# A change to a kernel

A Trainium2 kernel in raw Bass for eight cores. Each change is traced through the code before it is run; then its result is given, and at the end why.

## The inputs

From the reference program:

~~~python
D_MODEL = 2048
BATCH = 16
SEQ = 256
DEPTH = 1
DEC_BATCH = 4
DEC_SEQ = 4096
PAST_LEN = 512
GRID_W = 64
HEAD_DIM = 128
N_Q_HEADS = 8
N_KV_HEADS = 2
Q_PER_KV = N_Q_HEADS // N_KV_HEADS
ATTN_WIDTH = N_Q_HEADS * HEAD_DIM
KV_WIDTH = N_KV_HEADS * HEAD_DIM
POOL_WINDOWS = (2, 4, 8, 16)
N_POOL_GROUPS = len(POOL_WINDOWS)
POOL_WIDTH = D_MODEL - ATTN_WIDTH
POOL_GROUP_WIDTH = POOL_WIDTH // N_POOL_GROUPS
MIX_WIDTH = ATTN_WIDTH + POOL_WIDTH
IN_WIDTH = ATTN_WIDTH + 2 * KV_WIDTH + POOL_WIDTH
D_FF = 4 * D_MODEL
Q_BLOCK = 128
ROPE_THETA = 10000.0
ROPE_QUARTER = HEAD_DIM // 4
EPS = 1e-6
N_MOD = 6
DEEPNORM_ALPHA = (2.0 * DEPTH) ** 0.25
DEEPNORM_BETA = (8.0 * DEPTH) ** -0.25
def setup_inputs(seed: int = 0) -> dict:
    key = jax.random.key(seed)
    ks = jax.random.split(key, 24)
    f32 = jnp.float32
    nrm = lambda k, s: jax.random.normal(k, s, f32)
    return {
        "x_prompt": nrm(ks[0], (BATCH, SEQ, D_MODEL)),
        "x_sample": nrm(ks[1], (DEC_BATCH, DEC_SEQ, D_MODEL)),
        "cache_k": nrm(ks[2], (DEC_BATCH, DEPTH, PAST_LEN, N_KV_HEADS, HEAD_DIM)),
        "cache_v": nrm(ks[3], (DEC_BATCH, DEPTH, PAST_LEN, N_KV_HEADS, HEAD_DIM)),
        "c": nrm(ks[4], (DEC_BATCH, D_MODEL)),
        "c_ctx": nrm(ks[5], (D_MODEL,)),
        "w_mod": nrm(ks[6], (DEPTH, D_MODEL, N_MOD * D_MODEL)) * (0.5 * D_MODEL ** -0.5),
        "b_mod": nrm(ks[7], (DEPTH, N_MOD * D_MODEL)) * 0.02,
        "w_in": nrm(ks[8], (DEPTH, D_MODEL, IN_WIDTH)) * D_MODEL ** -0.5,
        "q_gain": 1.0 + 0.1 * nrm(ks[9], (DEPTH, HEAD_DIM)),
        "k_gain": 1.0 + 0.1 * nrm(ks[10], (DEPTH, HEAD_DIM)),
        "w_pool": nrm(ks[11], (DEPTH, N_POOL_GROUPS, POOL_GROUP_WIDTH, POOL_GROUP_WIDTH)) * POOL_GROUP_WIDTH ** -0.5,
        "pool_scale": 1.0 + 0.1 * nrm(ks[12], (DEPTH, POOL_WIDTH)),
        "w_out": nrm(ks[13], (DEPTH, MIX_WIDTH, D_MODEL)) * (MIX_WIDTH ** -0.5 * DEEPNORM_BETA),
        "ln1_g": 1.0 + 0.1 * nrm(ks[14], (DEPTH, D_MODEL)),
        "ln1_b": 0.02 * nrm(ks[15], (DEPTH, D_MODEL)),
        "w_ff1": nrm(ks[16], (DEPTH, D_MODEL, D_FF)) * D_MODEL ** -0.5,
        "w_ff2": nrm(ks[17], (DEPTH, D_FF, D_MODEL)) * (D_FF ** -0.5 * DEEPNORM_BETA),
        "ln2_g": 1.0 + 0.1 * nrm(ks[18], (DEPTH, D_MODEL)),
        "ln2_b": 0.02 * nrm(ks[19], (DEPTH, D_MODEL)),
    }
~~~

## The kernel

This version passes the check below. Parts that the changes do not touch are left out, as marked.

~~~python
import numpy as np
import concourse.bass as bass
import concourse.mybir as mybir
from concourse.bass_utils import run_bass_kernel_spmd
from contextlib import ExitStack
F32 = mybir.dt.float32
BF16 = mybir.dt.bfloat16
AF = mybir.ActivationFunctionType
ALU = mybir.AluOpType
AX = mybir.AxisListType
D = 2048
EPS = 1e-6
ALPHA = float(2.0 ** 0.25)
ATT_SCALE = float(128 ** -0.5)
EXP_ROOM = 35.0
N_CORES = 8
NW = 53200
KV, Q0, Q1, P0, P1 = range(5)
W_COL = {KV: 1024, Q0: 0, Q1: 512, P0: 1536, P1: 2048}
SEQ = [31, 0]
for _t in range(1, 15):
    SEQ += [16 + _t, _t]
SEQ += [15, 16]
N_SEQ = len(SEQ)
SLAB_ORDER = [P0, P1, KV, Q0, Q1]
def is_own(t):
    return t < 16
def has_pool(t):
    return t < 16 or t == 31 or t == 16
PG = []
# ... lines 31 to 34 left out
    PG.append(dict(kind="bias", slab=_k, ctx=True))
    for _j in range(4):
        PG.append(dict(kind="kv" if _k == KV else ("q" if _k in (Q0, Q1) else "p"), slab=_k, ctx=True, j=_j))
N_CTX = len(PG)
CTX_END = {_k: 1 + max(_n for _n, _g in enumerate(PG) if _g["slab"] == _k) for _k in SLAB_ORDER}
FIRST_G, LAST_G = {}, {}
# ... lines 41 to 43 left out
        PG.append(dict(kind="kv" if _k == KV else ("q" if _k in (Q0, Q1) else "p"), slab=_k, ctx=False, i=_i, t=_t))
    LAST_G[_i] = len(PG) - 1
N_PG = len(PG)
FOLD_N = [_n for _n, _g in enumerate(PG) if _g["kind"] == "fold"]
UN, PT = [], []
# ... lines 49 to 56 left out
N_UN = len(UN)
N_UCTX = sum(1 for _g in UN if _g["ctx"])
UNIT_K = {_g["t"]: _g["u"] for _g in UN if not _g["ctx"] and _g["kind"] == "kv"}
POOL_T = [31] + list(range(16)) + [16]
POOLS = [dict(ctx=True, j=_j) for _j in range(4)] + [dict(ctx=False, t=_t) for _t in range(16)]
# ... lines 62 to 77 left out
F_AT, F_ST = [16, 17, 18, 19], [-5, -4, 16, 17]
# ... lines 79 to 86 left out
BLK = []
# ... lines 88 to 95 left out
N_B = len(BLK)
CHUNKS = [32, 33, 34, 35] + SEQ
UNITS, U_BEG = [], []
# ... lines 99 to 103 left out
N_AU = len(UNITS)
JOBS = list(range(12)) + [16, 17, 18, 19] + [12, 13, 14, 15]
JOB_B0 = 9
TASKS = []
# ... lines 108 to 122 left out
    TASKS.append(sorted(_l, key=lambda e: e[0]))
N_JOB = len(JOBS)
X_BUF = [_j % 2 for _j in range(13)] + [2, 3, 1, 0, 2, 3, 1]
X_USE = [X_BUF[:_j].count(X_BUF[_j]) for _j in range(N_JOB)]
N_CONV1 = 8
TAIL = list(range(N_B - JOB_B0, N_JOB))
MIX_BLK = [4] * 4 + [12] * 4 + [16] * 4 + [8] * 4 + [20] * 4
F2 = N_F1
L2 = N_JOB
FRONT_AT = [(0, 3), (0, 6), (1, 4), (2, 4)]
def ln_done(l):
    return 4 * min(l, L2) + max(l - L2, 0)
class Carver:
    def __init__(self, big, base=0):
        self.big = big
        self.off = base
    def f32(self, n):
        ap = self.big[:, self.off:self.off + n]
        self.off += n
        return ap
    def bf16(self, n):
        words = (n + 1) // 2
        ap = self.big[:, self.off:self.off + words].bitcast(BF16)
        self.off += words
        return ap
def build_program():
    nc = bass.Bass("TRN2", target_bir_lowering=False)
    def din(name, shape):
        return nc.dram_tensor(name, list(shape), F32, kind="ExternalInput").ap()
    def dout(name, shape):
        return nc.dram_tensor(name, list(shape), F32, kind="ExternalOutput").ap()
# ... lines 154 to 174 left out
    ident = din("ident", [128, 128])
    ys = dout("ys", [2048, D])
    yp = dout("yp", [512, D])
    cko = dout("cko", [512, 256])
    cvo = dout("cvo", [512, 256])
    x1s = nc.dram_tensor("x1s", [2560, D], F32, kind="Internal").ap()
    wsc = nc.dram_tensor("wsc", [32 * 128, 8192], BF16, kind="Internal").ap()
    modr = nc.dram_tensor("modr", [2, 6 * D], F32, kind="Internal").ap()
    qts = nc.dram_tensor("qts", [20 * 128, 1024], BF16, kind="Internal").ap()
    mixs = nc.dram_tensor("mixs", [20 * 128, 2048], BF16, kind="Internal").ap()
    with ExitStack() as stk:
        big = stk.enter_context(nc.sbuf_tensor("big", [128, NW], F32))[:, :]
        psa = stk.enter_context(nc.psum_tensor("ps", [128, 4096], F32))[:, :]
        def sem(name):
            return stk.enter_context(nc.semaphore(name))
        def sems(*names):
            return [sem(n) for n in names]
        d_const, d_gn, d_wpl, d_b0, d_ck, d_cv, d_bands = sems("d_const", "d_gn", "d_wpl", "d_b0", "d_ck", "d_cv", "d_bands")
        d_mr0, d_m1, d_ko, d_vo, d_mix, d_g1, d_gp, d_tg = sems("d_mr0", "d_m1", "d_ko", "d_vo", "d_mix", "d_g1", "d_gp", "d_tg")
        d_w = [sem("d_w%d" % i) for i in range(5)]
        d_ms = [sem("d_ms%d" % i) for i in range(2)]
        d_x = [sem("d_x%d" % i) for i in range(2)]
        d_rope = [sem("d_rope%d" % i) for i in range(2)]
        d_qs = [sem("d_qs%d" % i) for i in range(4)]
        d_mp = [sem("d_mp%d" % i) for i in range(2)]
        d_qt = [sem("d_qt%d" % i) for i in range(3)]
        d_mx = [sem("d_mx%d" % i) for i in range(3)]
        d_xl = [sem("d_xl%d" % i) for i in range(4)]
        d_x1 = [sem("d_x1%d" % i) for i in range(4)]
        d_mh = [sem("d_mh%d" % i) for i in range(4)]
        d_br = [sem("d_br%d" % i) for i in range(2)]
        d_row = [sem("d_row%d" % i) for i in range(2)]
        d_wo = [sem("d_wo%d" % i) for i in range(4)]
        d_cv8 = [sem("d_conv%d" % i) for i in range(8)]
        d_half = [sem("d_half%d" % i) for i in range(5)]
        d_x2 = [sem("d_x2%d" % i) for i in range(4)]
        d_xf, d_xf0, d_t2, d_g2, d_m2 = sems("d_xf", "d_xf0", "d_t2", "d_g2", "d_m2")
        s_di, s_ai, s_pi = sems("s_di", "s_ai", "s_pi")
        s_wps, s_wt, s_wtp, s_wf = sems("s_wps", "s_wt", "s_wtp", "s_wf")
        s_ckt, s_cke, s_css, s_bv, s_bp = sems("s_ckt", "s_cke", "s_css", "s_bv", "s_bp")
        s_gg = sem("s_gg")
        s_cp, s_mp, s_mv, s_mt, s_mc, s_mh, s_bz = sems("s_cp", "s_mp", "s_mv", "s_mt", "s_mc", "s_mh", "s_bz")
        s_bn, s_ag, s_sq, s_rc, s_nb, s_xh, s_tr, s_uA, s_uD = sems("s_bn", "s_ag", "s_sq", "s_rc", "s_nb", "s_xh", "s_tr", "s_uA", "s_uD")
        s_pj, s_pt, s_us, s_ul, s_ur, s_rd, s_ad, s_kn, s_qr, s_qt, s_qe, s_vo, s_gt = sems(
            "s_pj", "s_pt", "s_us", "s_ul", "s_ur", "s_rd", "s_ad", "s_kn", "s_qr", "s_qt", "s_qe", "s_vo", "s_gt")
        s_bh, s_bs, s_bm, s_br, s_ws = sems("s_bh", "s_bs", "s_bm", "s_br", "s_ws")
        s_bd, s_pA, s_pD = sems("s_bd", "s_pA", "s_pD")
        s_S, s_ex, s_pv, s_pve, s_sc, s_sb, s_rs, s_nm = sems("s_S", "s_ex", "s_pv", "s_pve", "s_sc", "s_sb", "s_rs", "s_nm")
        s_om, s_og, s_oe = sems("s_om", "s_og", "s_oe")
        s_lb, s_la, s_lq, s_lr, s_ln, s_lx, s_lg, s_lo = sems("s_lb", "s_la", "s_lq", "s_lr", "s_ln", "s_lx", "s_lg", "s_lo")
        s_f1, s_rl, s_hq, s_f2, s_fg, s_fr, s_hs = sems("s_f1", "s_rl", "s_hq", "s_f2", "s_fg", "s_fr", "s_hs")
        PSB = [psa[:, b * 512:(b + 1) * 512] for b in range(8)]
        PSBb = [psa[:, b * 512:(b + 1) * 512].bitcast(BF16) for b in range(8)]
        def ps2(b0):
            return psa[:, b0 * 512:(b0 + 2) * 512]
        cvr = Carver(big)
        ident_f = cvr.f32(128)
        ident_b = cvr.bf16(128)
        ones_b = cvr.bf16(128)
        modA = cvr.f32(64)
        modB = cvr.f32(64)
        scT = cvr.bf16(32)
        scT3 = scT.rearrange("p (s k) -> p s k", k=16)
        shb = cvr.bf16(32).rearrange("p (k r) -> p k r", r=2)
        eps_t = cvr.f32(4)
        ebias = cvr.f32(4)
        sel = [cvr.f32(128) for _ in range(2)]
# ... lines 242 to 262 left out
        KT = c.bf16(36 * 256).rearrange("p (c h n) -> p c h n", h=2, n=128)
# ... lines 264 to 313 left out
        gate1 = [c.f32(D) for _ in range(2)]
# ... lines 315 to 320 left out
        rcp = c.f32(512)
# ... lines 322 to 331 left out
        def wslab(w, c0, k0=0):
            return w.rearrange("(k p) n -> p k n", p=128)[:, k0:k0 + 16, c0:c0 + 512]
        def mod_rows(k0, nk, v):
            return w_mod.rearrange("(k p) n -> p k n", p=128)[:, k0:k0 + nk, v * 2048:(v + 1) * 2048]
        def half_slot(h):
            return (h % 4, h // 4) if h < 24 else (3 * (h % 2), 6 + (h - 24) // 2)
        def scr(idx):
            return wsc[idx * 128:(idx + 1) * 128, :].rearrange("p (k n) -> p k n", n=512)
        conv = [(s, wslab(w_ff1, s * 512)) for s in range(16)]
        conv += [(16 + ds * 4 + kq, wslab(w_ff2, ds * 512, kq * 16)) for ds in range(4) for kq in range(4)]
        def hs_before(m, sl, h):
            def n(i):
                return (i + 1) // 2 if i <= 32 else 16 + (i - 32) - (i - 32) // 8
            return m * n(64) + n(2 * sl + h)
        HALF = []
# ... lines 347 to 356 left out
        def group_free(n):
            g = PG[n]
            if g["kind"] == "bias":
                return s_bs, n_bias[n] + 1
            if g["kind"] == "fold":
                return s_wf, g["w"] + 1
            if g["kind"] == "p":
                return s_pt, g["pi"] + 1
            return s_rd, g["u"] + 1
        def q_before(u):
            return sum(1 for g in UN[:u] if g["kind"] == "q")
        def tables(i):
            a = sum(2 if is_own(t) else 1 for t in SEQ[:i])
            return a + 1, a + 2
        OWN_OF = {i: sum(1 for t in SEQ[:i] if is_own(t)) for i in range(N_SEQ)}
        OWN_SEQ = [i for i in range(N_SEQ) if is_own(SEQ[i])]
        def pt_slot(g):
            return g["j"] if g["ctx"] else POOL_T.index(g["t"]) % 4
        def tile_row(p):
            return (16 + p["j"]) if p["ctx"] else p["t"]
        def pairs_end(b):
            return U_BEG[b + 1] // 2
        def pe_front(e, f, xh, tb):
            e.wait_ge(s_xh, f + 1)
            for kc in range(16):
                b = tb + kc // 8
                t = e.transpose(out=PSBb[b][:, (kc % 8) * 128:(kc % 8 + 1) * 128],
                                in_=xh[f % 2][:, kc * 128:(kc + 1) * 128], identity=ident_b)
                if kc % 8 == 7:
                    t.then_inc(s_tr, 1)
        def pe_startup(e):
# ... lines 388 to 399 left out
            e.wait_ge(s_bv, 2)
            e.matmul(PSB[5][:, 128:129], lhsT=sel[0][0:1, :], rhs=css[0:1, 9:10], start=True, stop=True).then_inc(s_bp, 1)
            e.wait_ge(s_cp, 2)
            for s in range(8):
# ... lines 404 to 410 left out
        def pe_fold_transpose(e, w):
            k, kc = P0 + w // 16, w % 16
            if kc == 0:
                e.wait_ge(d_w[k], 16)
                e.wait_ge(s_wps, 1)
                e.wait_ge(s_mv, 2)
                e.wait_ge(s_bv, 3)
            if w >= 2:
                e.wait_ge(s_wt, w - 1)
            for c in range(4):
                t = e.transpose(out=PSBb[6 + w % 2][:, c * 128:(c + 1) * 128], in_=W5[:, k, kc, c * 128:(c + 1) * 128], identity=ident_b)
            t.then_inc(s_wtp, 1)
# ... lines 423 to 464 left out
        def pe_unit_transpose(e, u):
            e.wait_ge(s_qr, u + 1)
            if u >= 1:
                e.wait_ge(s_qe, u)
            for h in range(2 if UN[u]["kind"] == "kv" else 4):
                t = e.transpose(out=PSBb[5][:, h * 128:(h + 1) * 128],
                                in_=qr[u % 2][:, h * 128:(h + 1) * 128], identity=ident_b)
            t.then_inc(s_qt, 1)
# ... lines 473 to 552 left out
        def pe_sel(e, b, hd, bank):
            e.wait_ge(s_sc, b + 1)
            e.matmul(PSB[bank], lhsT=sel[hd], rhs=sumq, start=True, stop=True).then_inc(s_sb, 1)
        def pe_mod_step(e, h, kk):
            i, z = half_slot(h)
            if kk == 0:
                e.wait_ge(d_mh[i], 16 * (z + 1))
            if h == 0 and kk == 0:
                e.wait_ge(s_cp, 4)
            for q in range(4):
                m = e.matmul(PSB[7][32 * q:32 * q + 32, :], lhsT=cpad[:, 2 * (h % 8) + kk, :], rhs=mhalf[i][:, kk, q * 512:(q + 1) * 512],
                             start=(kk == 0), stop=(kk == 1), tile_position=(0, 32 * q))
            if kk == 1:
                m.then_inc(s_mh, 1)
        def pe_job_step(e, j, ds, kc, bank):
            if ds == 0 and kc == 0:
                e.wait_ge(d_mx[j % 3], 16 * (j // 3 + 1))
            if j == 0 and kc == 0:
                e.wait_ge(d_wo[ds], 16)
            m = e.matmul(PSB[bank], lhsT=mx[j % 3][:, kc, :], rhs=wo[:, ds, kc, :], start=(kc == 0), stop=(kc == 15))
            if kc == 15:
                m.then_inc(s_om, 1)
        def task_free(kind, a):
            if kind == "mod":
                return s_mv, 3 + a
            if kind == "job":
                return s_og, 4 * a[0] + a[1] + 1
            return s_rs, 2 * a[0] + a[1] + 1
# ... lines 581 to 685 left out
        def pe_program(e):
            pe_startup(e)
            pe_pass1(e)
            held = pe_attention(e)
            pe_tail(e, held)
            pe_mlp(e)
        def act_front_root(e, f):
            mv = mvF[f % 4]
            e.wait_ge(s_ag, f + 1)
            e.activation(out=mv[:, 4:5], in_=mv[:, 1:2], func=AF.Ln, bias=eps_t[:, 0:1], scale=1.0).then_inc(s_sq, 1)
            e.wait_ge(s_sq, f + 1)
            e.activation(out=mv[:, 2:3], in_=mv[:, 4:5], func=AF.Exp, scale=-0.5).then_inc(s_rc, 1)
        def act_front_scale(e, f, x_ap, xh):
            mv = mvF[f % 4]
            e.wait_ge(s_nb, f + 1)
            if f >= 2:
                e.wait_ge(s_tr, 2 * (f - 1))
            e.activation(out=xh[f % 2], in_=x_ap, func=AF.Identity, bias=mv[:, 3:4], scale=mv[:, 2:3]).then_inc(s_xh, 1)
        def act_front_mod(e, f, tb, mod, setc, dst_fn):
            e.wait_ge(s_tr, 2 * f + 1)
            for kc in range(8):
                a = e.activation(out=dst_fn(kc), in_=PSBb[tb][:, kc * 128:(kc + 1) * 128], func=AF.Identity,
                                 bias=mod[:, 32 * setc + kc:32 * setc + kc + 1], scale=mod[:, 32 * setc + 16 + kc:32 * setc + 17 + kc])
            a.then_inc(s_uA, 1)
        def act_front_p1(e, f):
            if f < 4:
                e.wait_ge(s_mc, 2)
                act_front_mod(e, f, 0, modA, 1, lambda kc: uTp[:, f, kc, :])
                return
            i = f - 4
            e.wait_ge(s_tr, 2 * f + 1)
            if i >= 3:
                e.wait_ge(s_pj, LAST_G[i - 3] + 1)
            e.copy(out=uT[i % 3][:, 0:8, :], in_=PSBb[0].rearrange("p (k n) -> p k n", n=128)).then_inc(s_uA, 1)
        def act_startup(e):
            e.wait_ge(d_const, 32)
            e.preload_act_table_set("silu_and_others")
            e.activation(out=cv_sb, in_=cv_sb, func=AF.Silu).then_inc(s_ai, 1)
            e.preload_act_table_set("natural_log_exp_and_others")
            e.wait_ge(d_ck, 16)
# ... lines 726 to 733 left out
        def act_fold(e, w):
            e.wait_ge(s_wtp, w + 1)
            if w >= 3:
                e.wait_ge(s_pj, FOLD_N[w - 3] + 1)
            if w == 17:
                e.wait_ge(s_br, 1)
            e.copy(out=wpT[w % 3], in_=PSBb[6 + w % 2][:, 0:512]).then_inc(s_wt, 1)
        def act_consume(e, n):
# ... lines 742 to 761 left out
            if g["kind"] == "kv" and g["ctx"]:
# ... lines 763 to 765 left out
                if j >= 1:
                    e.wait_ge(d_vo, 16 * j)
                e.copy(out=vout, in_=o[:, 256:512]).then_inc(s_vo, 1)
            elif g["kind"] == "kv":
# ... lines 770 to 778 left out
        def act_unit_root(e, u):
            ss, nh = ssb[u % 4], 2 if UN[u]["kind"] == "kv" else 4
            e.wait_ge(s_us, u + 1)
            if u >= 4:
                e.wait_ge(s_ur, u - 3)
            e.activation(out=ss[:, 4:4 + nh], in_=ss[:, 0:nh], func=AF.Ln, bias=eps_t[:, 0:1], scale=1.0 / 128).then_inc(s_ul, 1)
            e.wait_ge(s_ul, u + 1)
            if u >= 4:
                e.wait_ge(s_qr, u - 3)
            e.activation(out=ss[:, 8:8 + nh], in_=ss[:, 4:4 + nh], func=AF.Exp, scale=-0.5).then_inc(s_ur, 1)
        def act_unit_out(e, u):
            g = UN[u]
# ... lines 791 to 795 left out
            else:
                q = q_before(u)
                if q >= 4:
                    e.wait_ge(d_qs[q % 4], 16 * (q // 4))
                elif q == 0:
                    e.wait_ge(s_wps, 1)
# ... lines 802 to 825 left out
                            e.wait_ge(d_mp[x % 2], 16 * (x // 2))
                        e.copy(out=mixP[x % 2][:, 0:4, :], in_=PSB[6].rearrange("p (a n) -> p a n", n=128)).then_inc(s_pA, 1)
        def act_ln_root(e, l):
            mv = mvL[l % 2]
            e.wait_ge(s_la, l + 1)
            e.activation(out=mv[:, 4:5], in_=mv[:, 1:2], func=AF.Ln, bias=eps_t[:, 0:1], scale=1.0).then_inc(s_lq, 1)
            e.wait_ge(s_lq, l + 1)
            e.activation(out=mv[:, 2:3], in_=mv[:, 4:5], func=AF.Exp, scale=-0.5).then_inc(s_lr, 1)
        def act_ln_piece(e, l, x_ap):
            mv = mvL[l % 2]
            e.wait_ge(s_ln, l + 1)
            e.activation(out=x_ap, in_=x_ap, func=AF.Identity, bias=mv[:, 3:4], scale=mv[:, 2:3]).then_inc(s_lx, 1)
        def act_values_out(e, b):
            e.wait_ge(s_pv, pairs_end(b))
            if b >= 1:
                e.wait_ge(s_nm, 2 * b)
            for jj in range(2):
                e.copy(out=pvu[:, jj * 512:(jj + 1) * 512], in_=PSB[4 + jj]).then_inc(s_pve, 1)
        def act_attention(e):
            e.wait_ge(s_bv, 4)
            for i, (b, c) in enumerate(UNITS):
                j = b - JOB_B0 - 1
                e.wait_ge(s_S, i + 1)
                if i >= 4:
                    e.wait_ge(s_pv, (i - 4) // 2 + 1)
                e.activation(out=PTe[i % 4], in_=ps2(2 * (i % 2)), func=AF.Exp, bias=ebias[:, 0:1], scale=ATT_SCALE).then_inc(s_ex, 1)
                if c == 0 and b > 0:
                    act_values_out(e, b - 1)
                if j >= 0 and c == 2:
                    act_ln_root(e, j)
                if j >= 0 and c in (14, 16, 18, 20):
                    p = (c - 14) // 2
                    act_ln_piece(e, j, xres[X_BUF[j]][:, p * 512:(p + 1) * 512])
            act_values_out(e, N_B - 1)
        def uT2_dst(t):
            return lambda kc: uT2[:, kc, t * 128:(t + 1) * 128]
        def act_tail(e):
            for st, j in enumerate(TAIL + [N_JOB]):
                act_ln_root(e, j - 1)
                for p in range(4):
                    act_ln_piece(e, j - 1, xres[X_BUF[j - 1]][:, p * 512:(p + 1) * 512])
                if 2 <= st < 6:
                    act_front_mod(e, F2 + st - 2, 2 * (st % 2), modB, 0, uT2_dst(st - 2))
                if st < 4:
                    act_front_root(e, F2 + st)
                    if st == 0:
                        e.wait_ge(s_nm, 2 * N_B)
                        e.wait_ge(d_mix, 32 * N_B)
                    act_front_scale(e, F2 + st, xf, xhats2)
        def act_mlp(e):
            for i in range(2):
                e.wait_ge(d_row[i], 32 * 2)
            for m in range(5):
                for k in range(64):
                    e.wait_ge(s_f1, 64 * m + k + 1)
                    if 64 * m + k >= 2:
                        e.wait_ge(s_hq, 64 * m + k - 1)
                    e.activation(out=rtmp[k % 2], in_=PSB[k % 4], func=AF.Relu).then_inc(s_rl, 1)
                    if m > 0 and k < 32:
                        l = L2 + 4 * (m - 1) + k // 8
                        if k % 8 == 1:
                            act_ln_root(e, l)
# ... lines 888 to 900 left out
        def act_program(e):
            act_startup(e)
            act_pass1(e)
            act_attention(e)
            act_tail(e)
            act_mlp(e)
        def dve_front_stats(e, f, x_ap):
            mv, st = mvF[f % 4], stF[f % 4]
            if f >= 4:
                e.wait_ge(s_xh, f - 3)
            for c in range(4):
                b = e.bn_stats(out=st[:, c * 6:(c + 1) * 6], in_=x_ap[:, c * 512:(c + 1) * 512])
            b.then_inc(s_bn, 1)
            e.wait_ge(s_bn, f + 1)
            e.bn_aggr(out=mv[:, 0:2], in_=st).then_inc(s_ag, 1)
        def dve_front_shift(e, f):
            mv = mvF[f % 4]
            e.wait_ge(s_rc, f + 1)
            e.tensor_scalar(out=mv[:, 3:4], in0=mv[:, 0:1], scalar1=-1.0, scalar2=mv[:, 2:3],
                            op0=ALU.mult, op1=ALU.mult).then_inc(s_nb, 1)
        def dve_front_mod(e, f, tb, mod, setc, dst_fn):
            e.wait_ge(s_tr, 2 * f + 2)
            for kc in range(8, 16):
                v = e.tensor_scalar(out=dst_fn(kc), in0=PSBb[tb + 1][:, (kc - 8) * 128:(kc - 7) * 128],
                                    scalar1=mod[:, 32 * setc + 16 + kc:32 * setc + 17 + kc], scalar2=mod[:, 32 * setc + kc:32 * setc + kc + 1],
                                    op0=ALU.mult, op1=ALU.add)
            v.then_inc(s_uD, 1)
        def dve_front_p1(e, f):
            if f < 4:
                dve_front_mod(e, f, 0, modA, 1, lambda kc: uTp[:, f, kc, :])
                return
            i = f - 4
            e.wait_ge(s_tr, 2 * f + 2)
            if i >= 3:
                e.wait_ge(s_pj, LAST_G[i - 3] + 1)
            e.tensor_copy(out=uT[i % 3][:, 8:16, :], in_=PSBb[1].rearrange("p (k n) -> p k n", n=128)).then_inc(s_uD, 1)
        def dve_pad(e, k):
            e.memset(cpad, 0.0).then_inc(s_cp, 1)
            e.wait_ge(s_cp, k + 1)
            if k == 0:
                e.wait_ge(s_di, 8)
            e.tensor_copy(out=cpad[:, :, 0:2], in_=scT.rearrange("p (s k) -> p k s", k=16)).then_inc(s_cp, 1)
        def dve_startup(e):
# ... lines 944 to 947 left out
            for jj in range(2):
                e.memset(sel[jj], 0.0).then_inc(s_di, 1)
            e.wait_ge(s_di, 5)
            for jj in range(2):
                e.memset(sel[jj][32 * jj:32 * jj + 1, :], 1.0)
                e.memset(sel[jj][64 + 32 * jj:65 + 32 * jj, :], 1.0).then_inc(s_di, 1)
            e.wait_ge(s_pi, 1)
            e.tensor_copy(out=scT, in_=PSB[0][:, 0:32]).then_inc(s_di, 1)
# ... lines 956 to 983 left out
            e.tensor_tensor(out=wpb.rearrange("p (w c) e -> p w c e", c=2), in0=wpf,
                            in1=psr.unsqueeze(2).to_broadcast([128, 4, 2, 256]), op=ALU.mult).then_inc(s_wps, 1)
        def dve_mod_rows(e):
            e.wait_ge(d_b0, 32)
            for v in range(2):
                e.wait_ge(s_mp, 4 * v + 4)
                e.tensor_tensor(out=brow0[:, v, :], in0=PSB[6 + v], in1=brow0[:, v, :], op=ALU.add).then_inc(s_mv, 1)
        def dve_mod_columns(e, k, bank, mod):
            e.wait_ge(s_mt, k)
            src = PSB[bank][:, 0:64].rearrange("p (s m) -> p s m", s=2)
            m3 = mod.rearrange("p (s m) -> p s m", s=2)
            if k == 1:
                e.tensor_copy(out=shb, in_=PSB[bank][:, 0:16].unsqueeze(2).to_broadcast([128, 16, 2]))
            e.tensor_copy(out=m3[:, :, 0:16], in_=src[:, :, 0:16]).then_inc(s_mc, 1)
            e.tensor_scalar_add(out=m3[:, :, 16:32], in0=src[:, :, 16:32], scalar1=1.0).then_inc(s_mc, 1)
            e.wait_ge(s_mc, 2 * k)
        def dve_bias(e, n):
# ... lines 1001 to 1005 left out
            if z >= 3:
                e.wait_ge(d_vo, 64)
            elif z >= 1:
                e.wait_ge(s_br, z)
# ... lines 1010 to 1014 left out
        def dve_unit_read(e, u):
            g = UN[u]
            nh = 2 if g["kind"] == "kv" else 4
            W = nh * 128
# ... lines 1019 to 1026 left out
            if g["ctx"]:
                gain = (g2k if g["kind"] == "kv" else g2q)[:, 0:128]
                e.tensor_tensor(out=t13, in0=o3, in1=gain.unsqueeze(1).to_broadcast([128, nh, 128]), op=ALU.mult).then_inc(s_rd, 1)
                return
            if g["kind"] == "kv":
# ... lines 1032 to 1040 left out
            if u == N_UCTX:
                e.wait_ge(d_ko, 64)
            for b in range(2):
                v = e.tensor_tensor(out=t25[:, :, :, b, :], in0=o5[:, :, :, 1 - b, :],
                                    in1=S4[:, :, b, :].unsqueeze(1).to_broadcast([128, nh, 2, 32]), op=ALU.mult)
            v.then_inc(s_rd, 1)
        def dve_unit_end(e, u):
            g = UN[u]
            nh = 2 if g["kind"] == "kv" else 4
            W = nh * 128
# ... lines 1051 to 1060 left out
            if g["ctx"] and g["kind"] == "kv":
                j = g["j"]
                kn = t2[u % 2][:, 0:256]
                if j >= 2:
                    e.wait_ge(d_ko, 16 * (j - 1))
                e.tensor_tensor(out=kn.rearrange("p (h n) -> p h n", n=128), in0=t13, in1=root, op=ALU.mult).then_inc(s_kn, 1)
                e.wait_ge(s_kn, j + 1)
# ... lines 1068 to 1070 left out
        def dve_slab_scale(e, si, half):
            k = SLAB_ORDER[si]
            e.wait_ge(s_pj, CTX_END[k])
            for kc in range(8 * half, 8 * half + 8):
                v = e.tensor_scalar_mul(out=W5[:, k, kc, :], in0=W5[:, k, kc, :], scalar1=modA[:, 16 + kc:17 + kc])
            if half == 1:
                v.then_inc(s_ws, 1)
# ... lines 1078 to 1105 left out
                    if POOLS[x]["at"] == n:
                        e.wait_ge(s_bd, 2 * x + 2)
                        if x >= 2:
                            e.wait_ge(d_mp[x % 2], 16 * (x // 2))
                        e.tensor_copy(out=mixP[x % 2][:, 4:8, :], in_=PSB[7].rearrange("p (a n) -> p a n", n=128)).then_inc(s_pD, 1)
                for f in range(N_F1):
                    if F_ST[f] == n:
                        e.wait_ge(d_x[f % 2], 16 * (f // 2 + 1))
                        dve_front_stats(e, f, xt[f % 2])
        def dve_sum_copy(e, b):
            e.wait_ge(s_pv, pairs_end(b))
            if b >= 1:
                e.wait_ge(s_sb, 2 * b)
            else:
                e.wait_ge(s_xh, N_F1)
            e.tensor_copy(out=sumq, in_=PSB[6]).then_inc(s_sc, 1)
        def dve_normalise(e, b, hd, bank):
            k = 2 * b + hd
            e.wait_ge(s_sb, k + 1)
            if k >= 1:
                e.wait_ge(s_nm, k)
            else:
                for i in range(4):
                    e.wait_ge(d_qs[i], 16 * 10)
            e.reciprocal(out=rcp, in_=PSB[bank]).then_inc(s_rs, 1)
            e.wait_ge(s_rs, k + 1)
            e.wait_ge(s_pve, k + 1)
            if hd == 0 and b >= 1:
                e.wait_ge(d_mix, 32 * b)
            e.tensor_tensor(out=mixB[:, hd * 512:(hd + 1) * 512], in0=pvu[:, hd * 512:(hd + 1) * 512], in1=rcp, op=ALU.mult).then_inc(s_nm, 1)
        def dve_mod_row(e, h):
            i = h // 8 % 2
            if h % 8 == 0:
                e.wait_ge(d_br[i], 32 * (h // 16 + 1))
            else:
                e.wait_ge(s_mv, 2 + h)
            e.wait_ge(s_mh, h + 1)
            e.tensor_tensor(out=brow[i], in0=PSB[7], in1=brow[i], op=ALU.add).then_inc(s_mv, 1)
        def dve_job(e, j, ds, bank):
            k = 4 * j + ds
            xr = xres[X_BUF[j]][:, ds * 512:(ds + 1) * 512]
            e.wait_ge(s_om, k + 1)
            if k >= 1:
                e.wait_ge(s_oe, k)
            if j == 0 and ds == 0:
                e.wait_ge(d_g1, 16)
            if JOBS[j] == 16 and ds == 0:
                e.wait_ge(d_gp, 16)
            e.tensor_tensor(out=gtmp1, in0=PSB[bank], in1=gate1[1 if JOBS[j] >= 16 else 0][:, ds * 512:(ds + 1) * 512], op=ALU.mult).then_inc(s_og, 1)
            e.wait_ge(s_og, k + 1)
            if ds == 0:
                e.wait_ge(d_xl[X_BUF[j]], 16 * (X_USE[j] + 1))
            e.scalar_tensor_tensor(out=xr, in0=xr, scalar=ALPHA, in1=gtmp1, op0=ALU.mult, op1=ALU.add).then_inc(s_oe, 1)
            e.wait_ge(s_oe, k + 1)
            if ds == 0 and j >= 4:
                e.wait_ge(s_la, j - 3)
            b = e.bn_stats(out=stL[j % 4][:, ds * 6:(ds + 1) * 6], in_=xr)
            if ds == 3:
                b.then_inc(s_lb, 1)
                dve_ln_mean(e, j)
        def dve_ln_mean(e, l):
            mv = mvL[l % 2]
            e.wait_ge(s_lb, l + 1)
            if l >= 2:
                e.wait_ge(s_lx, ln_done(l - 1))
            e.bn_aggr(out=mv[:, 0:2], in_=stL[l % 4]).then_inc(s_la, 1)
        def dve_ln_shift0(e, l):
            mv = mvL[l % 2]
            e.wait_ge(s_lr, l + 1)
            e.tensor_scalar(out=mv[:, 3:4], in0=mv[:, 0:1], scalar1=-1.0, scalar2=mv[:, 2:3],
                            op0=ALU.mult, op1=ALU.mult).then_inc(s_ln, 1)
        def ln_gain(e, c, x_ap, g_ap):
            e.wait_ge(s_lx, c + 1)
            e.tensor_tensor(out=x_ap, in0=x_ap, in1=g_ap, op=ALU.mult).then_inc(s_lg, 1)
        def ln_shift(e, c, x_ap, b_ap):
            e.wait_ge(s_lg, c + 1)
            e.tensor_tensor(out=x_ap, in0=x_ap, in1=b_ap, op=ALU.add).then_inc(s_lo, 1)
        def ln_piece(e, j, p):
            sl = slice(p * 512, (p + 1) * 512)
            ln_gain(e, 4 * j + p, xres[X_BUF[j]][:, sl], tab_g[:, sl])
            ln_shift(e, 4 * j + p, xres[X_BUF[j]][:, sl], tab_b[:, sl])
        def dve_attention(e):
# ... lines 1188 to 1193 left out
            for b in range(N_B):
# ... lines 1195 to 1198 left out
                for t, (_, kind, a) in enumerate(TASKS[b]):
# ... lines 1200 to 1209 left out
                    if left > 0:
                        if left == 4 and j == 0:
                            e.wait_ge(d_tg, 32)
                        for p in range(4 - left, 6 - left):
                            ln_piece(e, j, p)
                        left -= 2
        def dve_tail(e):
            def uT2_dst(t):
                return lambda kc: uT2[:, kc, t * 128:(t + 1) * 128]
            dve_sum_copy(e, N_B - 1)
            k = 0
            for st, j in enumerate(TAIL):
# ... lines 1222 to 1232 left out
                if st < 4:
                    e.wait_ge(d_xf0, 16 * (st + 1))
                    dve_front_stats(e, F2 + st, xf)
                    dve_front_shift(e, F2 + st)
            dve_ln_shift0(e, N_JOB - 1)
        def dve_mlp(e):
            def uT2_dst(t):
                return lambda kc: uT2[:, kc, t * 128:(t + 1) * 128]
# ... lines 1241 to 1257 left out
            def stats(m, ds, t):
                l = L2 + 4 * m + t
                e.wait_ge(s_fr, 16 * m + 4 * ds + t + 1)
                if ds == 0:
                    e.wait_ge(s_la, l - 3)
                b = e.bn_stats(out=stL[l % 4][:, ds * 6:(ds + 1) * 6], in_=xres2[t][:, ds * 512:(ds + 1) * 512])
                if ds == 3:
                    b.then_inc(s_lb, 1)
            def front(m, t):
                f = F2 + 4 * (m + 1) + t
                e.wait_ge(d_xf, 16 * (4 * m + t + 1))
                dve_front_stats(e, f, xf)
                dve_front_shift(e, f)
                if t == 0:
                    e.wait_ge(s_f1, 64 * m + 64)
                dve_front_mod(e, f, 2 * (f % 2), modB, 0 if m < 3 else 1, uT2_dst(t))
# ... lines 1274 to 1307 left out
        def dve_program(e):
            dve_startup(e)
            dve_pass1(e)
            dve_attention(e)
            dve_tail(e)
            dve_mlp(e)
        def load_conv(e, k):
            if k >= 8:
                e.wait_ge(d_cv8[k % 8], 16 * (k // 8))
            e.dma_start(out=scr(conv[k][0]), in_=conv[k][1]).then_inc(d_cv8[k % 8], 16)
        def pool_startup(e):
            e.dma_start(out=ckb, in_=ck.rearrange("(t p) c -> p t c", p=128)).then_inc(d_ck, 16)
            e.dma_start(out=Vb[:, 32:36, :], in_=cv.rearrange("(t p) c -> p t c", p=128)).then_inc(d_cv, 16)
            for s in range(8):
                if s >= 2:
                    e.wait_ge(s_mp, s - 1)
                e.dma_start(out=mslab[s % 2], in_=mod_rows(4 * (s % 4), 4, s // 4)).then_inc(d_ms[s % 2], 16)
            e.dma_start(out=bands_sb, in_=bands).then_inc(d_bands, 16)
            for k in (P0, P1, KV, Q0):
                e.dma_start(out=W5[:, k, :, :], in_=wslab(w_in, W_COL[k])).then_inc(d_w[k], 16)
            e.wait_ge(d_mr0, 32)
            e.dma_start(out=W5[:, Q1, :, :], in_=wslab(w_in, W_COL[Q1])).then_inc(d_w[Q1], 16)
        def pool_pass1(e):
# ... lines 1331 to 1371 left out
        def pool_tail(e):
            for j in range(TAIL[0] - 1, N_JOB):
                for p in range(4):
                    ln_piece(e, j, p)
        def pool_mlp(e):
# ... lines 1377 to 1382 left out
            e.dma_start(out=gate2, in_=modr[0:1, 20 * 512:24 * 512].to_broadcast([128, D])).then_inc(d_g2, 16)
            e.dma_start(out=tab_g, in_=ln2_g.to_broadcast([128, D])).then_inc(d_t2, 16)
            e.dma_start(out=tab_b, in_=ln2_b.to_broadcast([128, D])).then_inc(d_t2, 16)
            for m in range(5):
                if m > 0:
# ... lines 1388 to 1400 left out
                if m == 3:
                    e.wait_ge(s_fg, 64)
                    e.dma_start(out=gate2, in_=modr[1:2, 20 * 512:24 * 512].to_broadcast([128, D])).then_inc(d_g2, 16)
            for t in range(4):
                e.wait_ge(s_lo, ln_done(L2 + 16 + t + 1))
# ... lines 1406 to 1408 left out
        def pool_program(e):
            pool_startup(e)
            pool_pass1(e)
            pool_attention(e)
            pool_tail(e)
            pool_mlp(e)
        def sp_x(e, f):
            if f >= 2:
                e.wait_ge(s_xh, f - 1)
            src = xp[f * 128:(f + 1) * 128, :] if f < 4 else xs[SEQ[f - 4] * 128:(SEQ[f - 4] + 1) * 128, :]
            e.dma_start(out=xt[f % 2], in_=src).then_inc(d_x[f % 2], 16)
        def sp_rope(e, i):
            if i >= 2:
                e.wait_ge(s_gt, tables(i - 2)[1 if is_own(SEQ[i - 2]) else 0])
            e.dma_start(out=rope_b[i % 2], in_=rope[SEQ[i] * 128:(SEQ[i] + 1) * 128, :]).then_inc(d_rope[i % 2], 16)
        def sp_startup(e):
            e.dma_start(out=ident_f, in_=ident).then_inc(d_const, 16)
            e.dma_start(out=cv_sb, in_=cvec).then_inc(d_const, 16)
            e.dma_start(out=g2k[:, 0:128], in_=kg.to_broadcast([128, 128])).then_inc(d_gn, 16)
            e.dma_start(out=g2q[:, 0:128], in_=qg.to_broadcast([128, 128])).then_inc(d_gn, 16)
            e.dma_start(out=wpf.rearrange("p w c e -> p (w c) e"), in_=w_pool.rearrange("(a p) e -> p a e", p=128)).then_inc(d_wpl, 16)
            e.dma_start(out=psr.rearrange("p w e -> p (w e)"), in_=pool_scale.to_broadcast([128, 1024])).then_inc(d_wpl, 16)
            e.wait_ge(s_bz, 1)
            for r in range(2):
# ... lines 1433 to 1438 left out
            for r in range(2):
                e.dma_start(out=modr[r:r + 1, 0:4096].rearrange("o (v q n) -> (o q) v n", v=2, q=4), in_=brow0[r:r + 97:32, :, :]).then_inc(d_mr0, 16)
            e.wait_ge(d_mr0, 32)
            e.wait_ge(s_pi, 1)
            for s in range(2):
                e.dma_start(out=m_sb[32 * s:32 * s + 32, :],
                            in_=modr[s:s + 1, 0:4096].rearrange("o (m p) -> (o m) p", p=128)).then_inc(d_m1, 16)
        def sp_pass1(e):
            for n in range(SLOT0, SLOT1 + 4):
# ... lines 1448 to 1453 left out
                for u in range(N_UN):
                    g = UN[u]
                    if g["kind"] == "kv" and g["ctx"] and g["n"] + 2 == n:
                        j = g["j"]
                        e.wait_ge(s_vo, j + 1)
                        e.dma_start(out=cvo[j * 128:(j + 1) * 128, :], in_=vout).then_inc(d_vo, 16)
                        e.wait_ge(s_kn, j + 1)
                        e.dma_start(out=cko[j * 128:(j + 1) * 128, :], in_=t2[u % 2][:, 0:256]).then_inc(d_ko, 16)
                    if g["kind"] == "q" and g["n"] + 4 == n:
                        q, r = q_before(u), tile_row(g) * 128
                        h0 = 4 if g["slab"] == Q1 else 0
                        e.wait_ge(s_qe, u + 1)
                        e.dma_start(out=qts[r:r + 128, h0 * 128:(h0 + 4) * 128], in_=QTs[q % 4]).then_inc(d_qs[q % 4], 16)
                for x in range(len(POOLS)):
                    if POOLS[x]["at"] + 1 == n:
# ... lines 1469 to 1472 left out
                if n == SLOT1 - 4:
                    e.wait_ge(s_xh, N_F1)
                    for i in range(4):
                        e.wait_ge(d_qs[i], 16 * 4)
                    for b in range(3):
                        sp_queries(e, b)
        def sp_queries(e, b):
            d = BLK[b]
            if d["ctx"]:
                dst = QTr[b % 3].rearrange("p (h t n) -> p h t n", h=4, n=128)
                for t in range(2):
                    r = (16 + 2 * d["r"] + t) * 128
                    e.dma_start(out=dst[:, :, t, :], in_=qts[r:r + 128, d["h2"] * 512:(d["h2"] + 1) * 512].rearrange("p (h n) -> p h n", n=128)).then_inc(d_qt[b % 3], 16)
                return
            dst = QTr[b % 3].rearrange("p (h t n) -> p h t n", h=2, n=128)
            r = d["g"] * 512
            for z, h in enumerate(d["heads"]):
                e.dma_start(out=dst[:, z, :, :], in_=qts[r:r + 512, h * 128:(h + 1) * 128].rearrange("(t p) n -> p t n", p=128)).then_inc(d_qt[b % 3], 16)
        def sp_mix_store(e, b):
            d = BLK[b]
            e.wait_ge(s_nm, 2 * b + 2)
            if d["ctx"]:
                src = mixB.rearrange("p (h t n) -> p h t n", h=4, n=128)
                for t in range(2):
                    r = (16 + 2 * d["r"] + t) * 128
                    e.dma_start(out=mixs[r:r + 128, d["h2"] * 512:(d["h2"] + 1) * 512].rearrange("p (h n) -> p h n", n=128), in_=src[:, :, t, :]).then_inc(d_mix, 16)
                return
            src = mixB.rearrange("p (h t n) -> p h t n", h=2, n=128)
            r = d["g"] * 512
            for z, h in enumerate(d["heads"]):
                e.dma_start(out=mixs[r:r + 512, h * 128:(h + 1) * 128].rearrange("(t p) n -> p t n", p=128), in_=src[:, z, :, :]).then_inc(d_mix, 16)
        def sp_mix_load(e, j):
            if j >= 3:
                e.wait_ge(s_om, 4 * (j - 2))
            e.wait_ge(d_mix, 32 * MIX_BLK[j])
            r = JOBS[j] * 128
            e.dma_start(out=mx[j % 3].rearrange("p k n -> p (k n)"), in_=mixs[r:r + 128, :]).then_inc(d_mx[j % 3], 16)
        def sp_residual(e, j):
            if X_USE[j] >= 1:
                e.wait_ge(d_x1[X_BUF[j]], 16 * X_USE[j])
            T = JOBS[j]
            src = xs[T * 128:(T + 1) * 128, :] if T < 16 else xp[(T - 16) * 128:(T - 15) * 128, :]
            e.dma_start(out=xres[X_BUF[j]], in_=src).then_inc(d_xl[X_BUF[j]], 16)
        def sp_x1(e, j):
            r = JOBS[j] * 128
            e.wait_ge(s_lo, 4 * (j + 1))
            e.dma_start(out=x1s[r:r + 128, :], in_=xres[X_BUF[j]]).then_inc(d_x1[X_BUF[j]], 16)
        def sp_brow(e, v):
            if v >= 4:
                e.wait_ge(d_row[v % 2], 32)
            for r in range(2):
                e.dma_start(out=brow[v % 2][r:r + 97:32, :], in_=b_mod[0:1, v * 2048:(v + 1) * 2048].rearrange("o (q n) -> (o q) n", q=4)).then_inc(d_br[v % 2], 16)
        def sp_attention(e):
            for s, v in ((s_pj, N_PG), (s_qr, N_UN), (s_qe, N_UN), (s_gt, 48), (s_bd, 2 * len(POOLS)), (s_pA, len(POOLS)), (s_pD, len(POOLS))):
                e.wait_ge(s, v)
            for i in range(4):
                e.wait_ge(d_qs[i], 16 * 10)
            for i in range(2):
                e.wait_ge(d_mp[i], 16 * 10)
            e.wait_ge(s_bz, 3)
            for v in (2, 3):
                sp_brow(e, v)
            e.dma_start(out=tab_g, in_=ln1_g.to_broadcast([128, D])).then_inc(d_tg, 16)
            e.dma_start(out=tab_b, in_=ln1_b.to_broadcast([128, D])).then_inc(d_tg, 16)
            for b in range(N_B):
                j = b - JOB_B0
# ... lines 1539 to 1551 left out
                if b == 4:
                    e.wait_ge(d_row[0], 32)
                    e.dma_start(out=gate1[0], in_=modr[0:1, 8 * 512:12 * 512].to_broadcast([128, D])).then_inc(d_g1, 16)
                if b == 8:
                    e.wait_ge(s_mh, 24)
                    for i in range(2):
                        sp_residual(e, i)
                    for i in range(2):
                        sp_mix_load(e, i)
                if b == 12:
                    e.wait_ge(d_row[0], 64)
                    e.wait_ge(d_row[1], 32)
                    e.wait_ge(s_mc, 2)
                    e.wait_ge(s_mt, 1)
                    for s in range(2):
                        e.dma_start(out=m_sb[32 * s:32 * s + 32, :],
                                    in_=modr[s:s + 1, 12 * 512:20 * 512].rearrange("o (m p) -> (o m) p", p=128)).then_inc(d_m2, 16)
                if b == 16:
                    e.wait_ge(s_mh, 31)
                    e.dma_start(out=gate1[1], in_=modr[1:2, 8 * 512:12 * 512].to_broadcast([128, D])).then_inc(d_gp, 16)
                if j >= 1:
                    sp_x1(e, j - 1)
                    sp_residual(e, j + 1)
                if b + 3 < N_B:
                    e.wait_ge(s_S, U_BEG[b + 1])
                    sp_queries(e, b + 3)
        def sp_half(e, i):
            if i >= 5:
                e.wait_ge(HALF[i - 5][1], HALF[i - 5][2])
            e.dma_start(out=half_v[i % 5], in_=HALF[i][0]).then_inc(d_half[i % 5], 16)
        def sp_tail(e):
            for st, j in enumerate(TAIL):
                if j + 1 < N_JOB:
                    sp_mix_load(e, j + 1)
                if st == 1:
                    sp_mix_store(e, N_B - 1)
                    e.wait_ge(s_pv, pairs_end(N_B - 1))
                    e.wait_ge(s_sb, 2 * N_B)
                    for x in (13, 14):
                        sp_residual(e, x)
# ... lines 1592 to 1595 left out
                if st < 4:
                    if st >= 1:
                        e.wait_ge(s_xh, F2 + st)
                    else:
                        e.wait_ge(s_mh, 32)
                        for i in range(2):
                            e.wait_ge(d_x1[i], 16 * 2)
                    e.dma_start(out=xf, in_=x1s[st * 128:(st + 1) * 128, :]).then_inc(d_xf0, 16)
                sp_x1(e, j - 1)
                for x in range(j + 1, N_JOB):
# ... lines 1606 to 1608 left out
        def sp_mlp(e):
            e.wait_ge(d_ko, 64)
            e.wait_ge(d_vo, 64)
            for i in range(2, 4):
                e.wait_ge(d_x1[i], 16 * X_BUF.count(i))
            for i in range(3, len(HALF)):
                sp_half(e, i)
        def sp_program(e):
            sp_startup(e)
            sp_pass1(e)
            sp_attention(e)
            sp_tail(e)
            sp_mlp(e)
        with nc.Block() as block:
            @block.tensor
            def _(e):
                pe_program(e)
            @block.scalar
            def _(e):
                act_program(e)
            @block.vector
            def _(e):
                dve_program(e)
            @block.gpsimd
            def _(e):
                pool_program(e)
            @block.sync
            def _(e):
                sp_program(e)
# ... lines 1638 to 1652 left out
def _band(w, kind):
    half = w // 2
    A = np.zeros((128, 128), np.float64)
# ... lines 1656 to 1658 left out
        if kind in ("mid", "first", "last"):
# ... lines 1660 to 1678 left out
def _bands(hf):
    main = ["mid", "first" if hf == 0 else "mid", "mid" if hf == 0 else "last", "first", "last"]
    side = ["m1", "p1", "zero" if hf == 0 else "m1", "p1" if hf == 0 else "zero"]
    out = np.zeros((128, 20 * 128 + 16 * 8), np.float32)
    for wi, w in enumerate((2, 4, 8, 16)):
        for ki, k in enumerate(main):
            c = (ki * 4 + wi) * 128
            out[:, c:c + 128] = _band(w, k)
        for ki, k in enumerate(side):
            c = 2560 + (ki * 4 + wi) * 8
            out[:, c:c + 8] = _band(w, k)[:, 0:8] if ki % 2 == 0 else _band(w, k)[:, 120:128]
    return out
_NC_CACHE = {}
# ... lines 1692 to 1734 left out
~~~

## The check

Each version is built for the chip and then run in the instruction-level simulator with its race detector on. The run must end, and the outputs must be finite and agree with the reference within bounds. A version can fail by a data race, a semaphore race, a deadlock, NaN or inf, wrong values, a read of memory that it has not written, or a refusal by the build. The simulator fills memory that was never written with NaN and refuses most reads of bytes that still belong to an earlier tile. The race detector takes semaphore waits and drains, with what follows from them, as order. Queue order serves between TensorE's matmuls and transposes, except in the row-tile case below; on another engine it does not order a compute instruction's write after an earlier compute instruction's read, whatever the distance. It also counts as data races, when nothing orders them, two engines on one PSUM bank and 32-partition quadrant, reads included; two matmuls from different row tiles of one tiling mode into one bank and quadrant; and two Pool instructions in which different Q7 cores both read or both write the same 16 partitions, the cores being counted from each operand's start partition. A wait on an engine's compute instruction covers its earlier compute instructions. Most reads of SBUF or PSUM bytes last written under another tensor's name are refused, padding included.

## Change 1, to the kernel above

~~~diff
--- before.py
+++ after.py
@@ -190,7 +190,7 @@
         def sems(*names):
             return [sem(n) for n in names]
         d_const, d_gn, d_wpl, d_b0, d_ck, d_cv, d_bands = sems("d_const", "d_gn", "d_wpl", "d_b0", "d_ck", "d_cv", "d_bands")
-        d_mr0, d_m1, d_ko, d_vo, d_mix, d_g1, d_gp, d_tg = sems("d_mr0", "d_m1", "d_ko", "d_vo", "d_mix", "d_g1", "d_gp", "d_tg")
+        d_mr0, d_m1, d_ko, d_vo, d_mix, d_g1, d_tg = sems("d_mr0", "d_m1", "d_ko", "d_vo", "d_mix", "d_g1", "d_tg")
         d_w = [sem("d_w%d" % i) for i in range(5)]
         d_ms = [sem("d_ms%d" % i) for i in range(2)]
         d_x = [sem("d_x%d" % i) for i in range(2)]
@@ -220,6 +220,7 @@
         s_bh, s_bs, s_bm, s_br, s_ws = sems("s_bh", "s_bs", "s_bm", "s_br", "s_ws")
         s_bd, s_pA, s_pD = sems("s_bd", "s_pA", "s_pD")
         s_S, s_ex, s_pv, s_pve, s_sc, s_sb, s_rs, s_nm = sems("s_S", "s_ex", "s_pv", "s_pve", "s_sc", "s_sb", "s_rs", "s_nm")
+        s_re = sem("s_re")
         s_om, s_og, s_oe = sems("s_om", "s_og", "s_oe")
         s_lb, s_la, s_lq, s_lr, s_ln, s_lx, s_lg, s_lo = sems("s_lb", "s_la", "s_lq", "s_lr", "s_ln", "s_lx", "s_lg", "s_lo")
         s_f1, s_rl, s_hq, s_f2, s_fg, s_fr, s_hs = sems("s_f1", "s_rl", "s_hq", "s_f2", "s_fg", "s_fr", "s_hs")
@@ -841,6 +842,17 @@
                 e.wait_ge(s_nm, 2 * b)
             for jj in range(2):
                 e.copy(out=pvu[:, jj * 512:(jj + 1) * 512], in_=PSB[4 + jj]).then_inc(s_pve, 1)
+        def act_reciprocal(e, b, hd, bank):
+            k = 2 * b + hd
+            e.wait_ge(s_sb, k + 1)
+            if k >= 1:
+                e.wait_ge(s_nm, k)
+            else:
+                for i in range(4):
+                    e.wait_ge(d_qs[i], 16 * 10)
+            e.activation(out=rcp, in_=PSB[bank], func=AF.Ln).then_inc(s_rs, 1)
+            e.wait_ge(s_rs, k + 1)
+            e.activation(out=rcp, in_=rcp, func=AF.Exp, scale=-1.0).then_inc(s_re, 1)
         def act_attention(e):
             e.wait_ge(s_bv, 4)
             for i, (b, c) in enumerate(UNITS):
@@ -851,16 +863,24 @@
                 e.activation(out=PTe[i % 4], in_=ps2(2 * (i % 2)), func=AF.Exp, bias=ebias[:, 0:1], scale=ATT_SCALE).then_inc(s_ex, 1)
                 if c == 0 and b > 0:
                     act_values_out(e, b - 1)
+                for u, kind, a in TASKS[b]:
+                    if kind == "sel" and (c == u + 2 if d_long(b) else c == u):
+                        act_reciprocal(e, a[0], a[1], 7)
                 if j >= 0 and c == 2:
                     act_ln_root(e, j)
                 if j >= 0 and c in (14, 16, 18, 20):
                     p = (c - 14) // 2
                     act_ln_piece(e, j, xres[X_BUF[j]][:, p * 512:(p + 1) * 512])
             act_values_out(e, N_B - 1)
+        def d_long(b):
+            return not BLK[b]["ctx"]
         def uT2_dst(t):
             return lambda kc: uT2[:, kc, t * 128:(t + 1) * 128]
         def act_tail(e):
             for st, j in enumerate(TAIL + [N_JOB]):
+                if st == 1:
+                    for hd in range(2):
+                        act_reciprocal(e, N_B - 1, hd, hd)
                 act_ln_root(e, j - 1)
                 for p in range(4):
                     act_ln_piece(e, j - 1, xres[X_BUF[j - 1]][:, p * 512:(p + 1) * 512])
@@ -1121,14 +1141,7 @@
             e.tensor_copy(out=sumq, in_=PSB[6]).then_inc(s_sc, 1)
         def dve_normalise(e, b, hd, bank):
             k = 2 * b + hd
-            e.wait_ge(s_sb, k + 1)
-            if k >= 1:
-                e.wait_ge(s_nm, k)
-            else:
-                for i in range(4):
-                    e.wait_ge(d_qs[i], 16 * 10)
-            e.reciprocal(out=rcp, in_=PSB[bank]).then_inc(s_rs, 1)
-            e.wait_ge(s_rs, k + 1)
+            e.wait_ge(s_re, k + 1)
             e.wait_ge(s_pve, k + 1)
             if hd == 0 and b >= 1:
                 e.wait_ge(d_mix, 32 * b)
@@ -1150,7 +1163,7 @@
             if j == 0 and ds == 0:
                 e.wait_ge(d_g1, 16)
             if JOBS[j] == 16 and ds == 0:
-                e.wait_ge(d_gp, 16)
+                e.wait_ge(d_g1, 32)
             e.tensor_tensor(out=gtmp1, in0=PSB[bank], in1=gate1[1 if JOBS[j] >= 16 else 0][:, ds * 512:(ds + 1) * 512], op=ALU.mult).then_inc(s_og, 1)
             e.wait_ge(s_og, k + 1)
             if ds == 0:
@@ -1568,7 +1581,7 @@
                                     in_=modr[s:s + 1, 12 * 512:20 * 512].rearrange("o (m p) -> (o m) p", p=128)).then_inc(d_m2, 16)
                 if b == 16:
                     e.wait_ge(s_mh, 31)
-                    e.dma_start(out=gate1[1], in_=modr[1:2, 8 * 512:12 * 512].to_broadcast([128, D])).then_inc(d_gp, 16)
+                    e.dma_start(out=gate1[1], in_=modr[1:2, 8 * 512:12 * 512].to_broadcast([128, D])).then_inc(d_g1, 16)
                 if j >= 1:
                     sp_x1(e, j - 1)
                     sp_residual(e, j + 1)
~~~

### Trace

1. The diff, hunk by hunk.
 - Semaphore list: `d_gp` goes, and `d_g1` now serves both gate loads.
 - `s_re` is added.
 - `act_reciprocal` is added on ScalarE. It waits `s_sb`, then `s_nm` or `d_qs`, does Ln from `PSB[bank]` into `rcp` with `s_rs`, then Exp in place with `s_re`.
 - `act_attention`: per unit, `sel` tasks of `TASKS[b]` call it on bank 7 at `c == u + 2` (long) or `c == u` (context).
 - `d_long` is added. `act_tail` calls it at `st == 1` for block `N_B - 1`, banks 0 and 1.
 - `dve_normalise`: the reciprocal, its `s_sb`, `s_nm` and `d_qs` waits and the `s_rs` wait go; `s_re >= k + 1` comes in.
 - `dve_job`: `d_gp >= 16` becomes `d_g1 >= 32`. `sp_attention`: the second gate load increments `d_g1`.

2. `d_g1` first. Can the wait `d_g1 >= 16` of job 0 be met by a mixture of two DMAs? The Trainium skill (DMA page) warns that two DMAs in flight on one semaphore can fill each other's count. The first load is issued at `b == 4`, the second at `b == 16`. At `b = 15`, `j = 6` and `sp_x1(e, 5)` waits `s_lo >= 24`. During attention `s_lo` comes from VectorE's `ln_piece`, downstream of job 0's wait on `d_g1`. So the first DMA has landed and its wait has passed before the second is issued. Job 12 (`JOBS[12] == 16`) then waits 32, reachable only with both complete. That merge is sound.

3. Operands of the new activations. Ln reads a PSUM bank as F32 and writes `rcp`, an F32 SBUF tile of 512; Exp reads and writes `rcp`. ScalarE may read PSUM and write SBUF. Ln and Exp sit in `natural_log_exp_and_others`, preloaded in `act_startup`. Numerically, exp(-ln s) is 1/s for positive s, and the sums are sums of exponentials. Legal, and finite for the expected range.

4. Overwriting `rcp`. For k = 1, `s_nm >= 1` covers the read of `rcp` by normalise 0; for k = 39, `s_nm >= 39` covers normalise 38. For k = 0 the `d_qs` waits moved along with the block. What VectorE had observed before its first `dve_sum_copy`, including `s_xh >= N_F1`, passes on through `s_sc`, the PE's `pe_sel` and `s_sb`. The in-place Exp is kept behind Ln by `e.wait_ge(s_rs, k + 1)`, and VectorE's multiply behind Exp by `s_re >= k + 1`.

5. Bank 7. Does the PE overwrite it while ScalarE reads? `task_free` for `sel` returns `s_rs, 2 * a[0] + a[1] + 1`, and `s_rs` is now incremented by the Ln, the only PSUM read. The read itself starts after `s_sb >= k + 1`. The bank number that `pe_attention` uses is left out, but `pe_mod_step` and `dve_mod_row` name `PSB[7]` as a task bank. Nothing printed contradicts the order.

6. Blocking inside attention. ScalarE now stops at `s_sb` after the Exp of unit `u + 2`. Could the PE stop on `task_free` before it issues the scores that ScalarE needs? `TASKS` (lines 108 to 122) and `pe_attention` are left out, so the spacing of `sel` and following tasks cannot be decided here. This stays open and is not counted.

7. Counts at the end of attention. The lines that fill `BLK` (88 to 95) are left out, but the printed constants fit N_B = 20: `MIX_BLK` ends at 20, and `d_mix` rises 32 per block. The argument needs only the symbol. A block's sums are complete only after its last values pair: `dve_sum_copy(e, b)` waits `s_pv >= pairs_end(b)`, and `dve_tail` opens with `dve_sum_copy(e, N_B - 1)`. So no `TASKS[b]` with b ≤ N_B - 1 can serve `sel` of block N_B - 1, and the diff itself sends that block to `act_tail`. When ScalarE leaves `act_attention`, `s_re` is at most 2·(N_B - 1) = 38.

8. `act_tail`, run by hand. `st = 0`, `j = TAIL[0] = 11`: the `st == 1` block is skipped. `act_ln_root(e, 10)` and four `act_ln_piece` run. `2 <= st < 6` is false. `st < 4` is true, so `act_front_root(e, F2)` runs, and then, under `if st == 0:`,
 `e.wait_ge(s_nm, 2 * N_B)` and `e.wait_ge(d_mix, 32 * N_B)`.
 That is `s_nm >= 40` and `d_mix >= 640`.

9. Who can raise `s_nm` to 40? The only printed increment is the last line of `dve_normalise`, one per (b, hd). Increments 39 and 40 belong to k = 38 and k = 39, block 19. Each now begins with `e.wait_ge(s_re, k + 1)`, so `s_re >= 39` and `s_re >= 40`. The only increments of `s_re` are the Exp instructions of `act_reciprocal`. Numbers 39 and 40 come from `act_reciprocal(e, N_B - 1, hd, hd)` at `st == 1`, on the same in-order ScalarE stream, behind the wait of step 8.

10. Is there another way out? Before the change VectorE made the reciprocals after `s_sb` alone, so `s_nm` reached 40 while ScalarE stood in `st = 0`. Now ScalarE waits at `st = 0` for VectorE, and VectorE waits for ScalarE's `st = 1`. `d_mix >= 640` is equally out of reach: `sp_mix_store(e, N_B - 1)` waits `s_nm >= 2 * 19 + 2 = 40`. For `s_nm`, left-out lines 1222 to 1232 of `dve_tail` matter only by where they call `dve_normalise`. No placement supplies `s_re = 39`, since the whole body of the function is printed.

11. Remaining place: banks 0 and 1 in the tail. The `pe_tail` lines are left out, so whether its last `sel` uses banks `hd` is not visible. ScalarE never reaches those reads, so it does not matter for the forecast.

12. Weighing. The gate semaphore merge and the `rcp` order hold by printed lines, and nothing printed contradicts the bank 7 order; the spacing in step 6 is open, and would itself be a hang. The cycle of steps 8 to 10 holds on every schedule: ScalarE at `st = 0` waits for `s_nm` 40, VectorE waits for `s_re` 39, and ScalarE would give that only at `st = 1`. The forecast is that the run stops in a deadlock at the start of the tail.

Verdict before the run: it deadlocks (chance of passing: 2 in 100).

### Result

The version deadlocked.

~~~text
DeadlockException: Deadlock detected!
simulate(): machine quiescent with 5 timeline(s) still parked — deadlock:
  Core 0: ACT waits for DVE, DVE waits for ACT.
  Core 0: ACT is stuck at I-26541 (EventSemaphore, just before kernel.py:696): s_ag (Sem200) is 36 and must be >= 37. DVE I-30605 (BNStatsAggregate, kernel.py:935) would add 1, but comes 18 instructions after I-30587, where DVE is stuck; 19 more instructions would add to it.
  Core 0: DVE is stuck at I-30587 (EventSemaphore, just before kernel.py:1148): s_re (Sem237) is 38 and must be >= 39. ACT I-26554 (Activation, kernel.py:855) would add 1, but comes 13 instructions after I-26541, where ACT is stuck; 1 more instruction would add to it.
  Core 0: PL is stuck at I-33007 (EventSemaphore, just before kernel.py:1192): s_lx (Sem246) is 44 and must be >= 45. ACT I-26565 (Activation, kernel.py:838) would add 1, but comes 24 instructions after I-26541, where ACT is stuck; 55 more instructions would add to it.
  Core 0: SP is stuck at I-33837 (EventSemaphore, just before kernel.py:1516): s_nm (Sem236) is 38 and must be >= 40. DVE I-30590 (TensorTensor, kernel.py:1148) would add 1, but comes 3 instructions after I-30587, where DVE is stuck; 1 more instruction would add to it.
  Core 0: PE is stuck at I-10741 (EventSemaphore, just before kernel.py:384): s_rs (Sem235) is 38 and must be >= 40. ACT I-26552 (Activation, kernel.py:853) would add 1, but comes 11 instructions after I-26541, where ACT is stuck; 1 more instruction would add to it.
~~~

## Trying a fix

Steps 7 to 10 found this cycle. One wait ahead of theirs, ACT stops at `st == 0` in `act_front_root`: `s_ag` is 36, needs 37. DVE, before that aggregate, needs `s_re` 39; ACT gives it only at `st == 1`. The reciprocals must precede `act_front_root(e, F2 + st)` at `st == 0`.

~~~diff
--- before.py
+++ after.py
@@ -879,7 +879,4 @@
         def act_tail(e):
             for st, j in enumerate(TAIL + [N_JOB]):
-                if st == 1:
-                    for hd in range(2):
-                        act_reciprocal(e, N_B - 1, hd, hd)
                 act_ln_root(e, j - 1)
                 for p in range(4):
@@ -888,4 +885,7 @@
                     act_front_mod(e, F2 + st - 2, 2 * (st % 2), modB, 0, uT2_dst(st - 2))
                 if st < 4:
+                    if st == 0:
+                        for hd in range(2):
+                            act_reciprocal(e, N_B - 1, hd, hd)
                     act_front_root(e, F2 + st)
                     if st == 0:
~~~

The message shows ACT reaching the new place with `s_nm` at 38 and `s_lx` at 44. PE waits for `s_rs` 40, so its last selections should be issued. The two reciprocals then release DVE's normalises, its statistics and `s_nm` 40. The counts stay the same. The remaining risk is the left-out tail: banks `hd` are likely, not printed, and a race hidden by the deadlock may appear. Passing is likely. Chance of passing: 86 in 100.

The patched version passed the check.

The run confirms that the place of the two calls, behind ScalarE's `st == 0` waits, was the fault; the patched version was not run on a chip. The patch cures the cycle and keeps the reciprocals on ScalarE, with no wait added. "One wait ahead of theirs" is false: between `s_ag` and `s_nm` stands the `s_sq` wait of `act_front_root`, so it is two. The forecast marked the tail's banks as a guess at left-out lines.

## Why change 1 failed

The deciding rule comes from the code and the message: an increment placed behind a wait on the same engine cannot help to meet that wait. Before the change VectorE made these reciprocals itself, after waits that needed no later ScalarE instruction. A chip would hang as well: the Trainium skill's hang page lists an unsatisfiable set of semaphore waits as a cause.

The trace in hindsight. The forecast was right. Steps 7 and 9 decided it: `s_re` stops at 38 and its 39th increment is placed at `st == 1`.

Step 8 is false in "`act_front_root(e, F2)` runs": its first wait, `s_ag >= 37`, finds 36. Step 12 repeats this in "ScalarE at `st = 0` waits for `s_nm` 40"; the wait met is `s_ag` 37. The `s_nm` cycle is real in the code but lies two waits further on, after the `s_sq` wait of `act_front_root`, and SP is parked on `s_nm`. Step 10 is also false in "after `s_sb` alone": the removed lines waited for `s_nm` (or `d_qs`) as well, as step 1 lists; none of these needed a later ScalarE instruction, so the conclusion stands.

Step 6's doubt is settled: attention ran to its end, with `s_re` at 38, and the patched version, which keeps those calls, passes. The `d_g1` merge of step 2 also stands in the patched version. Steps 5, 6, 10 and 11 named left-out lines; those of step 10 hold the order of `dve_tail`'s calls, which only the message shows.

To carry over. When an operation moves to another engine, list every wait that precedes its new place on that in-order stream, from the first one met, and check that none needs a result which any engine, directly or through others, delivers only after the moved operation.
